# A change to a kernel

A Trainium2 kernel in raw Bass. Each change is traced through the code before it is run; then its result is given, and at the end why.

## The inputs

From the reference program:

~~~python
D_MODEL = 1024
BATCH = 1
SEQ = 512
DEPTH = 2
HEAD_DIM = 64
FOX_HEADS = 6
DIFF_HEADS = 4
DIFF_QK_DIM = 32
DIFF_V_DIM = 64
DSA_HEADS = 6
DSA_KV_DIM = 64
IDX_HEADS = 4
IDX_DIM = 64
DSA_TOPK = 256
ROPE_THETA = 500000.0
ROPE_FRACTION = 4
Q_BLOCK = 128
NORM_EPS = 1e-6
FFN_HIDDEN = -(-8 * D_MODEL // (3 * 256)) * 256
MIX_WIDTH = FOX_HEADS * HEAD_DIM + DIFF_HEADS * DIFF_V_DIM + DSA_HEADS * HEAD_DIM
SPLIT_SIZES = (
    FOX_HEADS * HEAD_DIM,
    FOX_HEADS * HEAD_DIM,
    FOX_HEADS * HEAD_DIM,
    FOX_HEADS,
    DIFF_HEADS * 2 * DIFF_QK_DIM,
    DIFF_HEADS * 2 * DIFF_QK_DIM,
    DIFF_HEADS * DIFF_V_DIM,
    DSA_HEADS * HEAD_DIM,
    DSA_KV_DIM,
    DSA_KV_DIM,
    IDX_HEADS * IDX_DIM,
    IDX_DIM,
    IDX_HEADS,
)
IN_WIDTH = sum(SPLIT_SIZES)
GRID_W = 64
CTX_LEN = 256
ROPE_THETA_2 = 10000.0
A_HEADS = 8
A_KV_HEADS = 2
A_WINDOW = 128
A_BLOCK = 128
B_HEADS = 8
B_Q_LORA = 384
B_KV_LORA = 256
B_NOPE = 64
B_ROPE = 32
B_V = 64
B_BLOCK = 128
def setup_inputs(seed=0):
    out = dict(first_inputs(seed))
    for name, value in second_inputs(seed + 1).items():
        if name != "x":
            out[name + "_2"] = value
    return out
def setup_inputs(seed=0):
    import zlib
    import numpy as np
    out = dict(_drawn_inputs(seed))
    spreads = {}
    factors = {'attn_norm': 4.018,
     'fox_qn': 8.0,
     'fox_kn': 8.0,
     'diff_qn': 8.0,
     'diff_kn': 8.0,
     'diff_lk1': 4.837,
     'diff_lq2': 2.741,
     'diff_subln': 8.0,
     'dsa_qn': 8.0,
     'dsa_kn': 8.0,
     'ffn_norm': 4.813,
     'ctx_2': 3.185,
     'ada_b_2': 8.0,
     'norm_g_2': 8.0,
     'a_sink_2': 8.0,
     'b_q_norm_g_2': 8.0,
     'b_w_uq_2': 5.306,
     'b_kv_norm_g_2': 8.0,
     'c_rpb_2': 8.0}
    for name, (base, spread) in spreads.items():
        noise = np.random.default_rng([zlib.crc32(name.encode()), seed]).standard_normal(out[name].shape)
        drawn = base * np.exp(spread * noise) if base else spread * noise
        out[name] = __import__('jax').numpy.asarray(drawn.astype(out[name].dtype))
    for name, factor in factors.items():
        out[name] = (out[name] * factor).astype(out[name].dtype)
    return out
~~~

## The kernel

This version passes the check below. Parts that the changes do not touch are left out, as marked.

~~~python
from contextlib import ExitStack
import numpy as np
import concourse.bass as bass
from concourse import mybir
F32 = mybir.dt.float32
F32R = mybir.dt.float32r
ALU = mybir.AluOpType
ACT = mybir.ActivationFunctionType
AX = mybir.AxisListType
ds = bass.ds
P = 128
DM = 1024
KD = DM // P
S = 512
CTX = 256
DEPTH = 2
# ... lines 17 to 32 left out
FFN = 2816
KF = FFN // P
# ... lines 35 to 40 left out
CH = 16
ROWS = [("fox_qn", 64), ("fox_kn", 64), ("diff_qn", 32), ("diff_kn", 32), ("dsa_qn", 64), ("dsa_kn", 64),
# ... lines 43 to 58 left out
CONST_W = _n
# ... lines 60 to 74 left out
    put("colmask", np.tile(np.where(ok[::-1], 0, NEG), (2, 1)))
# ... lines 76 to 97 left out
    def add(self, counts, times=1):
        for k, v in counts.items():
            self[k] = self[k] + v * times
    def at(self, counts, i):
        b = Base(self)
        for k, v in counts.items():
            b[k] = self[k] + i * v
        return b
class Chain:
    def __init__(self, sem):
        self.sem, self.n = sem, 1
# ... lines 109 to 114 left out
def build_program(nc, I, consts, out):
    ctx = ExitStack()
    with ctx:
        BASE, END = 16512, 229344
        off = [BASE]
        def at(name, shape, dt, offset):
            size = int(np.prod(shape[1:])) * 4
            assert offset + size <= END, (name, offset + size)
            return nc.alloc_sbuf_tensor_at(name, shape, dt, offset=offset)
# ... lines 124 to 151 left out
        R = X0 + KD * S * 4
# ... lines 153 to 194 left out
        act_hi = at("act_hi", [P, KF, S], F32R, R + 32768)
        act_lo = at("act_lo", [P, KF, S], F32R, R + 32768 + 45056)
# ... lines 197 to 228 left out
        q_c = at("q_c", [P, KD, S], F32, B1)
        k_c = at("k_c", [P, KD, ALL], F32, B1 + 16384)
# ... lines 231 to 236 stand in the diff
        gate_row = at("gate_row", [P, DM], F32, R)
        final_row = at("final_row", [P, DM], F32, R + 4096)
# ... lines 239 to 279 left out
        masked_dram = nc.dram_tensor("masked_scratch", [CH // 2, P, 2, 14, 64], F32).ap()
        sems = {}
        def semaphore(name):
            sems[name] = ctx.enter_context(nc.semaphore(name))
            return sems[name]
        class Signals:
            pass
        sig = Signals()
        sig.x_loaded = semaphore("x_loaded")
        sig.x_half0 = semaphore("x_half0")
        sig.x_half1 = semaphore("x_half1")
        sig.consts = semaphore("consts")
        sig.pad_done = semaphore("pad_done")
        sig.pad_store = semaphore("pad_store")
        sig.out_stored = semaphore("out_stored")
        sig.out_scaled = semaphore("out_scaled")
        sig.w_high_done = semaphore("w_high_done")
        sig.w_low_done = semaphore("w_low_done")
        sig.w_used = semaphore("w_used")
        sig.bank_done = semaphore("bank_done")
        sig.evac_act = semaphore("evac_act")
        sig.evac_vec = semaphore("evac_vec")
        sig.sq_ready = semaphore("sq_ready")
        sig.sq_added = semaphore("sq_added")
        sig.ctx_copied = semaphore("ctx_copied")
        sig.gate_scaled = semaphore("gate_scaled")
        sig.silu_scaled = semaphore("silu_scaled")
        sig.sum_step = semaphore("sum_step")
        sig.root_ready = semaphore("root_ready")
        sig.inv_ready = semaphore("inv_ready")
        sig.full_ready = semaphore("full_ready")
        sig.part_high = semaphore("part_high")
        sig.part_low = semaphore("part_low")
        sig.ctx_part = semaphore("ctx_part")
        sig.staged_ready = semaphore("staged_ready")
        sig.qk_bank = semaphore("qk_bank")
        sig.qk_ready = semaphore("qk_ready")
        sig.scores_ready = semaphore("scores_ready")
        sig.max_ready = semaphore("max_ready")
        sig.probs_ready = semaphore("probs_ready")
        sig.probs_turned = semaphore("probs_turned")
        sig.turned_ready = semaphore("turned_ready")
        sig.turned_second = semaphore("turned_second")
        sig.sum_inverse = semaphore("sum_inverse")
        sig.o_ready = semaphore("o_ready")
        sig.o_done = semaphore("o_done")
        sig.eps_ready = semaphore("eps_ready")
        sig.parts_squared = semaphore("parts_squared")
        sig.parts_summed = semaphore("parts_summed")
        sig.parts_rooted = semaphore("parts_rooted")
        sig.parts_ready = semaphore("parts_ready")
        sig.gate_signed = semaphore("gate_signed")
        sig.gate_logs = semaphore("gate_logs")
        sig.gate_ready = semaphore("gate_ready")
        sig.gates_summed = semaphore("gates_summed")
        sig.gate_copied = semaphore("gate_copied")
        sig.gate_low = semaphore("gate_low")
        sig.idx_rotated = semaphore("idx_rotated")
        sig.z_store0 = semaphore("z_store0")
        sig.z_store1 = semaphore("z_store1")
        sig.z_load0 = semaphore("z_load0")
        sig.silu_ready = semaphore("silu_ready")
        sig.prod_ready = semaphore("prod_ready")
        sig.bias_load0 = semaphore("bias_load0")
        sig.bias_load1 = semaphore("bias_load1")
        sig.bias_raw = semaphore("bias_raw")
        sig.bias_masked = semaphore("bias_masked")
        sig.bias_stored = semaphore("bias_stored")
        sig.pool_prep = semaphore("pool_prep")
        sig.mod_ready = semaphore("mod_ready")
        sig.side_landed = semaphore("side_landed")
        sig.ada_landed0 = semaphore("ada_landed0")
        sig.ada_landed1 = semaphore("ada_landed1")
        sig.ada_half = semaphore("ada_half")
        sig.ada_added = semaphore("ada_added")
        sig.ada_done = semaphore("ada_done")
        sig.ada_taken = semaphore("ada_taken")
        sig.cond_ready = semaphore("cond_ready")
        sig.x_turned = semaphore("x_turned")
        sig.w_gated = semaphore("w_gated")
        sig.gate_stored = semaphore("gate_stored")
        sig.gate_landed = semaphore("gate_landed")
        sig.x_copied = semaphore("x_copied")
        sig.idx_staged = semaphore("idx_staged")
        sig.idx_turned = semaphore("idx_turned")
        sig.idx_copied = semaphore("idx_copied")
        sig.idx_scores = semaphore("idx_scores")
        sig.idx_relu = semaphore("idx_relu")
        sig.idx_used = semaphore("idx_used")
        sig.combined = semaphore("combined")
        sig.inverse_wide = semaphore("inverse_wide")
        sig.qk_high = semaphore("qk_high")
        sig.wide_ready = semaphore("wide_ready")
        sig.o_scaled = semaphore("o_scaled")
        sig.fold_ready = semaphore("fold_ready")
        sig.fold_taken = semaphore("fold_taken")
        sig.pair_squared = semaphore("pair_squared")
        sig.pair_summed = semaphore("pair_summed")
        sig.pair_rooted = semaphore("pair_rooted")
        sig.pair_inverse = semaphore("pair_inverse")
        sig.pair_wide = semaphore("pair_wide")
        sig.pair_done = semaphore("pair_done")
        sig.keep_ready = semaphore("keep_ready")
        sig.half_scored = semaphore("half_scored")
        sig.sink_ready = semaphore("sink_ready")
        sig.sink_exp = semaphore("sink_exp")
        sig.rope_staged = semaphore("rope_staged")
        sig.keys_staged = semaphore("keys_staged")
        sig.pair_staged = semaphore("pair_staged")
        names = list(sems)
        landed = [ctx.enter_context(nc.semaphore(f"w_landed{i}")) for i in range(2)]
        vec_chain, act_chain, pool_chain, pe_chain, sp_chain = (
            ctx.enter_context(nc.semaphore(n)) for n in ("vec_steps", "act_steps", "pool_steps", "pe_steps", "sp_steps"))
# ... lines 393 to 395 left out
        def cst(name):
            lo, hi = CONST_AT[name]
            return con[:, lo:hi]
# ... lines 399 to 421 left out
        def claim(e, bank):
            if bank in bank_free:
                name, value = bank_free[bank]
                e.wait_ge(sems[name], value)
# ... lines 426 to 436 left out
        class Stage:
            counts = {}
            paced = 0
            chase = False
            aside = False
            joined = False
# ... lines 443 to 446 left out
        class Product(Stage):
            ring = 8
            def __init__(self, mode, src, groups, kts, width, hi, lo, evac, tokens=S, k_at=0, paced=0, joined=False):
# ... lines 450 to 454 left out
                self.all_banks = self.tiles * (2 if self.spill else 1)
# ... lines 456 to 462 stand in the diff
                self.per.update(evac.counts(self))
                self.counts = {k: v * groups for k, v in self.per.items()}
                if self.pieces % 2 == 0:
                    self.per["pair"] = self.pieces // 2
                self.counts["pair"] = self.pieces * groups // 2
# ... lines 468 to 472 left out
            def order(self):
# ... lines 474 to 495 left out
            def sync(self, e, B, L, ch):
                for b, i, odd in self.each(B):
                    at_k = 0
                    for j, nk in enumerate(self.kts):
                        if self.held and i == 0 and j == 1:
                            e.wait_ge(sig.scores_ready, B["scores_ready"])
# ... lines 502 to 509 stand in the diff
                        cut(e, B, j + odd, self.kts[j] * self.columns(i))
# ... lines 511 to 517 left out
            def scalar(self, e, B, L, ch):
                for b, i, odd in self.each(B):
                    self.cuts(e, b, i, odd, cut_high)
                    self.evac.scalar(e, b, L, self, i, ch)
# ... lines 522 to 525 left out
            def beside(self, e, B, L, i, j, n):
                pass
            def tensor(self, e, B, L, ch):
# ... lines 529 to 531 left out
                for b, i, odd in self.each(B):
                    k0, width = self.k_at, self.columns(i)
                    for j, nk in enumerate(self.kts):
# ... lines 535 to 537 left out
                        first, last = j == 0, j == self.pieces - 1
# ... lines 539 to 609 left out
            def __init__(self, c, heads, width, at_, gains, turn):
                self.c, self.heads, self.width, self.at, self.gains, self.turn = c, heads, width, at_, gains, turn
# ... lines 612 to 624 left out
            def __init__(self, hi, lo, norm):
                super().__init__("tok", None, len(IN_GROUPS), [4, 4], 512, hi, lo, RowsOut(self.target), paced=KD)
                self.norm, self.early = norm, 1
                n = len(self.parts)
                self.counts.update({"sum_step": 1, "root_ready": 1, "inv_ready": 1, "side_landed": 16 * 4,
                                    "parts_squared": n, "parts_summed": n, "parts_rooted": n, "parts_ready": n,
                                    "gate_signed": 1, "gate_logs": 1, "gate_ready": 1, "gates_summed": 1, "gate_copied": 1, "gate_low": 1,
                                    "idx_rotated": 1, "idx_staged": 1, "idx_turned": 3, "idx_copied": 3, "idx_scores": 6, "idx_relu": 12,
                                    "idx_used": 12})
# ... lines 634 to 908 left out
            def scalar(self, e, B, L, st, i, ch):
                pass
# ... lines 911 to 917 left out
            def __init__(self, dst, scale=1.0, view=lambda a: a):
                self.dst, self.scale, self.view = dst, scale, view
# ... lines 920 to 937 left out
            def scalar(self, e, B, L, st, i, ch):
                self.share(e, B, L, st, i, 0)
# ... lines 940 to 942 left out
            def __init__(self, dst):
                super().__init__(lambda i, m, t0: dst(i, m))
            def scalar(self, e, B, L, st, i, ch):
                e.wait_ge(sig.inv_ready, B["inv_ready"] + 1)
                self.share(e, B, L, st, i, 0)
# ... lines 948 to 962 left out
            def __init__(self, gate=None, follow=None):
                self.gate, self.follow = gate, follow
# ... lines 965 to 987 left out
            def __init__(self, k0, buf):
                self.k0, self.buf = k0, buf
            def counts(self, st):
                return {"evac_act": st.all_banks, "z_store0": 16 * (st.tiles // 2), "z_store1": 16 * (st.tiles // 2)}
# ... lines 992 to 1007 left out
            def __init__(self, k0):
                self.k0 = k0
                g = VEC_AT["b_q_norm_g_2"]
                self.gain = lambda c: cols[:, g + c:g + c + 1]
# ... lines 1012 to 1050 left out
            def gpsimd(self, e, B, L, ch):
                for b, i, odd in self.each(B):
                    self.evac.gpsimd(e, b, L, self, i, ch)
        class InvertedOut(CopyOut):
            def __init__(self, group, dst, view=lambda a: a):
                super().__init__(dst, view=view)
                self.group = group
# ... lines 1058 to 1064 left out
            def __init__(self, *args, **kw):
                super().__init__(*args, **kw)
                self.counts.update({"sum_step": 1, "root_ready": 1, "inv_ready": 1})
# ... lines 1068 to 1098 left out
            def __init__(self, *args, **kw):
                super().__init__(*args, **kw)
                self.counts["side_landed"] = 16 * self.pieces
# ... lines 1102 to 1109 left out
        class GateUp(Product):
            ring = 7
            late = ("bank_done", "gate_scaled", "silu_ready", "silu_scaled", "prod_ready", "part_high", "part_low", "sum_step", "root_ready", "inv_ready")
            def __init__(self, hi, lo, evac, norm):
                super().__init__("feat", None, FFG, [4, 4], 512, hi, lo, evac, paced=KD)
                self.norm, self.early = norm, 1
                self.per["bank_done"] = 2
                self.counts["bank_done"] = 2 * FFG
                self.counts.update({"sum_step": 1, "root_ready": 1, "inv_ready": 1})
                self.ada = Modulation()
                self.counts.update(self.ada.counts)
# ... lines 1121 to 1129 left out
            def scalar(self, e, B, L, ch):
                for b, i, odd in self.each(B):
                    if i == 0:
                        self.norm.root_wide(e, b)
                    self.cuts(e, b, i, odd, cut_high)
                    self.evac.scalar(e, b, L, self, i, ch)
# ... lines 1136 to 1150 left out
            def gpsimd(self, e, B, L, ch):
                for b, i, odd in self.each(B):
                    self.evac.gpsimd(e, b, L, self, i, ch)
# ... lines 1154 to 1179 left out
        class GatedOut(Evac):
# ... lines 1181 to 1189 left out
            def scalar(self, e, B, L, st, i, ch):
                for m in range(2):
                    e.wait_ge(sig.gate_scaled, B["gate_scaled"] + m + 1)
                    e.activation(gated[:, m, :], gated[:, m, :], ACT.Silu).then_inc(sig.silu_ready, 1)
                for m in range(2):
                    e.wait_ge(sig.prod_ready, B["prod_ready"] + m + 1)
                    e.activation(act_hi[:, i * 2 + m, :], gated[:, m, :], ACT.Copy).then_inc(sig.part_high, 1)
            def gpsimd(self, e, B, L, st, i, ch):
                for m in range(2):
                    e.wait_ge(sig.silu_ready, B["silu_ready"] + m + 1)
                    e.tensor_tensor(gated[:, m, :], gated[:, m, :], inv_wide[:], ALU.mult).then_inc(sig.silu_scaled, 1)
            def gates(self, e, B, st, i):
                for m in range(2):
                    self.need(e, B, st, m)
                    e.wait_ge(sig.part_low, B["part_low"])
                    e.tensor_tensor(gated[:, m, :], ps[:, st.bank(i, m), :], inv_wide[:], ALU.mult).then_inc(sig.gate_scaled, 1)
            def products(self, e, B, st, i):
# ... lines 1207 to 1210 left out
                for m in range(2):
                    e.wait_ge(sig.part_high, B["part_high"] + m + 1)
# ... lines 1213 to 1219 stand in the diff
                self.tiles, self.spill, self.tokens, self.width, self.all_banks = KD, False, S, DM, KD
                self.paced = paced
                self.pieces, self.next_size, self.groups, self.first_bank = len(kts), 2048, 1, 0
                self.counts = {"piece": self.pieces, "pair": self.pieces // 2, "w_high_done": self.pieces,
                               "w_low_done": self.pieces, "w_used": self.pieces, "bank_done": KD - 1}
# ... lines 1225 to 1233 left out
            def all_cuts(self, e, B, cut):
                for j in range(1 + self.early, self.pieces):
                    cut(e, B, j, self.kts[j] * DM)
                if self.next_size:
                    cut(e, B, self.pieces, self.next_size)
            def scalar(self, e, B, L, ch):
                for j in range(1 + self.early, self.pieces):
                    cut_high(e, B, j, self.kts[j] * DM)
                    if self.guest and j == 4:
# ... lines 1243 to 1253 stand in the diff
                    need_piece(e, B, j)
                    wh = w_high[j % 2][:, 0:nk * DM].rearrange("p (k c) -> p k c", k=nk)
                    wl = w_low[j % 2][:, 0:nk * DM].rearrange("p (k c) -> p k c", k=nk)
                    first, last = j == 0, j == self.pieces - 1
                    for m in range(KD):
# ... lines 1259 to 1262 left out
                        for kk in range(nk):
                            if self.paced and m == 0:
                                e.wait_ge(sig.part_low, B["part_low"] - self.paced + k + kk + 1)
                            mm = three(e, ps[:, bank, :], wh[:, kk, m * P:(m + 1) * P], wl[:, kk, m * P:(m + 1) * P],
                                       self.hi[:, k + kk, :], self.lo[:, k + kk, :], "w", first and kk == 0, last and kk == nk - 1)
                        if last:
                            release(bank, B, self.evac.taken(self, m))
                            if m < KD - 1:
                                mm.then_inc(sig.bank_done, 1)
                    mm.then_inc(sig.w_used, 1)
                    k = k + nk
        class Gained(Stage):
            chase = True
            late = ("sq_ready", "sq_added", "part_high", "part_low")
            def __init__(self, L, name, squares_, size, opens=False):
                self.opens = opens
                self.gain = lambda k: cols[:, VEC_AT[name] + L * KD + k:VEC_AT[name] + L * KD + k + 1]
                self.squares_, self.size = squares_, size
                self.counts = {"part_high": KD, "part_low": KD, "sq_ready": KD, "sq_added": KD - 1}
# ... lines 1282 to 1297 left out
            def cut_chunk(self, e, B, k):
                e.wait_ge(sig.part_high, B["part_high"] + k + 1)
                e.scalar_tensor_tensor(out=h1_lo[:, k, :], in0=x_t[:, k, :], scalar=self.gain(k), in1=h1_hi[:, k, :].bitcast(F32),
                                       op0=ALU.mult, op1=ALU.subtract).then_inc(sig.part_low, 1)
            def cut_piece(self, e, B):
                cut_low(e, B, 1, self.size)
            def gpsimd(self, e, B, L, ch):
                for k in range(1, KD):
                    e.wait_ge(sig.sq_ready, B["sq_ready"] + k + 1)
                    if k > 1:
                        e.wait_ge(sig.sq_added, B["sq_added"] + k - 1)
                    e.tensor_tensor(square_sum[:], square_sum[:], self.squares_[:, k % 2, :], ALU.add).then_inc(sig.sq_added, 1)
# ... lines 1310 to 1337 left out
        class Split(Stage):
            def __init__(self, src, hi, lo, reverse=False, first=0, cut=None):
                turn = (lambda a: backwards(a)) if reverse else (lambda a: a)
                self.src = lambda k: turn(src[:, k, :])
                self.hi, self.lo = ((lambda k, a=a: a[:, k, :].rearrange("p (r c) -> p r c", c=64) if reverse else a[:, k, :]) for a in (hi, lo))
                self.first, self.cut = first, cut
                self.counts = {"part_high": KD - first, "part_low": KD - first}
            def scalar(self, e, B, L, ch):
                for k in range(self.first, KD):
                    e.activation(self.hi(k), self.src(k), ACT.Copy).then_inc(sig.part_high, 1)
                    if self.cut and k == self.first:
                        cut_high(e, B, 1, self.cut)
# ... lines 1350 to 1355 left out
        class Parts:
            def __init__(self, early, late):
                self.early, self.late = early, late
# ... lines 1359 to 1365 left out
        class WideUnit:
            def __init__(self, kind, group, head, chunk, t0, tiles, q, k, value, q_low=None, k_low=None):
                self.q_low, self.k_low = q_low, k_low
                self.kind, self.group, self.head, self.chunk, self.t0, self.tiles = kind, group, head, chunk, t0, tiles
                self.q, self.k, self.value = q, k, value
                self.cols = len(tiles) * P
        class WidePairs(Stage):
            ORDER = (("H0", 0), ("T1", 0), ("T1", 1), ("H0", 1), ("T1", 2), ("H1", 0), ("H0", 2), ("H1", 1), ("T0", 0), ("H1", 2), ("T0", 1), ("T0", 2))
            def __init__(self, units, turns, first_turn, prologue, o_all, vector_banks, grid=False, lows=()):
# ... lines 1375 to 1391 left out
                N, U = len(self.steps), len(units)
# ... lines 1393 to 1559 left out
            def scalar(self, e, B, L, ch):
                def copy_turned(i, bank):
                    _, g, dst, _, rows_, n, _, kind = self.turns[i]
                    e.wait_ge(sig.qk_bank, B["qk_bank"] + i + 1)
                    if i >= self.prologue and g >= 2:
                        last = max(s for s in range(self.N) if self.unit(s).group == g - 2)
# ... lines 1566 to 1600 left out
                def sink_exp(u):
                    a, b = self.col[self.first[u]], self.col[self.final[u] + 1]
                    e.wait_ge(sig.sink_ready, B["sink_ready"] + u + 1)
                    e.activation(sink_part[:, a:b], sink_part[:, a:b], ACT.Exp).then_inc(sig.sink_exp, 1)
# ... lines 1605 to 1607 left out
                def load_z(u):
                    x = self.units[u]
                    if u:
                        e.wait_ge(sig.wide_ready, B["wide_ready"] + (u if self.grid else u - u % 2))
                    e.dma_start(self.spread(u)[1], z_dram[:, x.chunk, x.t0:x.t0 + x.cols]).then_inc(sig.z_load0, 16)
                def load_bias(p):
                    e.dma_start(bias2[p % 2][:, :, 1:15, :], masked_dram[p]).then_inc(sems[f"bias_load{p % 2}"], 16)
                for i in range(self.prologue):
                    copy_turned(i, i)
                for par in range(2):
                    e.wait_ge(sems[f"z_store{par}"], B[f"z_store{par}"])
                load_z(0)
# ... lines 1620 to 1626 stand in the diff
                        copy_probs(s)
                    for i in self.mid.get(s, [])[:1]:
# ... lines 1629 to 1653 left out
            def vector(self, e, B, L, ch):
# ... lines 1655 to 1676 left out
                def grid_max(s, m):
                    (u, js), b = self.steps[s], self.base(s)
                    j = js[0]
                    if j == 0 and m == 0 and u:
# ... lines 1681 to 1687 stand in the diff
                    c = slice(2 * s + m, 2 * s + m + 1)
                    alone(e)
                    ch.step(e.tensor_tensor_reduce(a, a, bias, 1.0, seed2[:, c], ALU.add, ALU.max, max2[:, c]))
                    ch.wait(e)
                    e.tensor_scalar(neg_max2[:, c], max2[:, c], -1.0, None, ALU.mult).then_inc(sig.max_ready, 1)
                def sink_in(u):
# ... lines 1694 to 1696 left out
                    e.tensor_tensor(view(sink_part), view(neg_max2), bc(sink[:, x.head:x.head + 2].unsqueeze(1), [P, len(x.tiles), 2]),
                                    ALU.add).then_inc(sig.sink_ready, 1)
                def invert(u):
                    a, b = self.col[self.first[u]], self.col[self.final[u] + 1]
                    e.wait_ge(sig.probs_ready, B["probs_ready"] + 2 * self.final[u] + 2)
                    if self.units[u].kind == "window":
                        e.wait_ge(sig.sink_exp, B["sink_exp"] + u + 1)
# ... lines 1704 to 1710 left out
                    e.tensor_copy(dst, bc(sums_inv2[:, a:b].unsqueeze(2), [P, b - a, 64])).then_inc(sig.staged_ready, 1)
# ... lines 1712 to 1727 left out
                def low_part(k):
                    e.wait_ge(sig.part_high, B["part_high"] + k + 1)
                    e.tensor_tensor(o2_early_lo[:, k, :], o_all2[:, k, :], o2_hi[:, k, :].bitcast(F32), ALU.subtract).then_inc(sig.part_low, 1)
                def gate_wide(u):
                    x = self.units[u]
                    e.wait_ge(sig.inverse_wide, B["inverse_wide"] + u + 1)
                    e.wait_ge(sig.z_load0, B["z_load0"] + 16 * (u + 1 if self.grid else u + 2 - u % 2))
                    if u > 1 or (u and self.grid):
                        e.wait_ge(sig.o_scaled, B["o_scaled"] + (u if self.grid else u - 1))
# ... lines 1737 to 1740 left out
                    e.tensor_tensor(w, i, z, ALU.mult).then_inc(sig.wide_ready, 1)
                if not self.grid:
                    for kv in range(2):
                        key = qkv_a[:, :, 512 + 64 * kv:576 + 64 * kv]
                        e.tensor_copy(key_stage[kv][:].rearrange("p t (c w) -> p t c w", c=2),
                                      bc(key.unsqueeze(2), [P, NA, 2, 64])).then_inc(sig.keys_staged, 1)
                for i in range(self.prologue):
                    low_turned(i, i)
                def grid_iteration(s):
                    if s == self.N:
# ... lines 1751 to 1760 stand in the diff
                    if s - 1 in self.cut_at:
                        p, c = self.cut_at[s - 1]
# ... lines 1763 to 1784 left out
            def gpsimd(self, e, B, L, ch):
                if not self.grid:
                    e.tensor_copy(kvx[:, :, :, 128:160], bc(k_rope.unsqueeze(2), [P, NA, BH, 32])).then_inc(sig.rope_staged, 1)
                for u, x in enumerate(self.units):
                    e.wait_ge(sig.wide_ready, B["wide_ready"] + u + 1)
                    e.wait_ge(sig.o_done, B["o_done"] + u + 1)
                    e.tensor_tensor(self.o_all[:, x.chunk, x.t0:x.t0 + x.cols], o_raw2[:, 0:x.cols], self.spread(u)[0], ALU.mult).then_inc(sig.o_scaled, 1)
# ... lines 1792 to 1803 left out
        class PairAhead(Stage):
            counts = {"qk_high": 2, "qk_ready": 2}
            aside = joined = True
            def scalar(self, e, B, L, ch):
                e.wait_ge(sig.evac_act, B["evac_act"])
                e.wait_ge(sig.evac_vec, B["evac_vec"])
                for par in range(2):
                    e.wait_ge(sems[f"z_store{par}"], B[f"z_store{par}"])
                for c in range(2):
                    pair_high(e, 0, c)
# ... lines 1814 to 1842 stand in the diff
        for name, w in VEC_ROWS:
            VEC_AT[name] = n
            n += w
        FIRST, LOADS = 3 + len(VEC_ROWS), 1 + len(ROWS) + 1
        class Start(Stage):
# ... lines 1848 to 1851 left out
            def __init__(self, follow):
                self.follow = follow
            def sync(self, e, B, L, ch):
                first = layers[0][1]
                for half in range(2):
                    src = I["x"][0][:, 512 * half:512 * half + 512].rearrange("(t p) d -> p t d", p=P)
                    e.dma_start(x_rows[:, 0:NT, 512 * half:512 * half + 512], src).then_inc(sems[f"x_half{half}"], 16)
                    first.load(e, B, 0, 0, half)
                e.dma_start(con[:, P:], consts[:, P:]).then_inc(sig.consts, 16)
                for name, w in ROWS:
                    lo, hi = ROW_AT[name]
                    src = bass.AP(I[name].tensor, 0, [[0, P], [w, DEPTH], [1, w]])
                    e.dma_start(rows[:, :, lo:hi], src).then_inc(sig.consts, 16)
                e.dma_start(sink[:], bass.AP(I["a_sink_2"].tensor, 0, [[0, P], [1, 8]])).then_inc(sig.consts, 16)
            def gpsimd(self, e, B, L, ch):
                e.memset(pad_rows[:], 0.0).then_inc(sig.pool_prep, 1)
                e.memset(ones[:], 1.0).then_inc(sig.pool_prep, 1)
                e.wait_ge(sig.pool_prep, B["pool_prep"] + 2)
                e.dma_start(pad_rows[:, 0:15, 48:79], I["c_rpb_2"][0]).then_inc(sig.pad_done, 16)
                e.wait_ge(sig.pad_done, B["pad_done"] + 16)
                e.dma_start(pad_dram, pad_rows[:]).then_inc(sig.pad_store, 16)
                e.wait_ge(sig.pad_store, B["pad_store"] + 16)
# ... lines 1874 to 1886 left out
            def vector(self, e, B, L, ch):
                follow = Base(B)
# ... lines 1889 to 1907 left out
                ch.step(e.tensor_copy(band_r[:, 0:P], cst("before")))
# ... lines 1909 to 1945 left out
            def __init__(self, kind, group, n, chunk, row0, width, value):
                self.kind, self.group, self.n, self.chunk = kind, group, n, chunk
                self.row0, self.width, self.value = row0, width, value
            def rows(self, m):
                return slice(self.row0 + m * self.width, self.row0 + (m + 1) * self.width)
        class CausalPairs(Stage):
# ... lines 1952 to 1954 left out
            def __init__(self):
# ... lines 1956 to 1970 left out
                N, U = len(self.steps), len(self.units)
# ... lines 1972 to 2287 left out
            def __init__(self, l, sum_bank, wide_banks, context=None):
                self.l, self.sum_bank, self.wide_banks, self.context = l, sum_bank, wide_banks, context
                self.halves = [(x_t, S, 0, 0), (xc_t, CTX, S, 1)]
                self.summed = self.halves[:1] if context else self.halves
                self.nv = len(self.summed)
                self.counts = {"sq_ready": self.nv * KD, "sq_added": self.nv * (KD - 1), "sum_step": 1, "root_ready": 1, "inv_ready": 1,
                               "staged_ready": 2, "inverse_wide": 2, "full_ready": KD, "part_high": KD, "part_low": KD}
# ... lines 2295 to 2398 left out
            def __init__(self, parts, tmp):
                self.parts, self.tmp = parts, tmp
# ... lines 2401 to 2415 left out
        class GateIn(Stage):
            aside = joined = True
            def sync(self, e, B, L, ch):
                e.wait_ge(sig.gate_stored, B["gate_stored"] + 16)
                e.wait_ge(sig.evac_vec, B["evac_vec"])
                e.dma_start(gate_first[:], across(gate_dram)).then_inc(sig.gate_landed, 16)
        class RowsProduct(WideProduct):
            PIECES = 4
            def __init__(self, src, hi, lo):
                self.src, self.hi, self.lo = src, hi, lo
                self.pieces, self.next_size, self.groups, self.first_bank = self.PIECES, 0, 1, 0
                self.paced, self.all_banks, self.first_size = KD, 2 * NT, 2 * DM
                self.counts = {"piece": self.pieces, "pair": self.pieces // 2, "w_high_done": self.pieces,
                               "w_low_done": self.pieces, "w_used": self.pieces - 1}
# ... lines 2430 to 2481 left out
            def tensor(self, e, B, L, ch):
# ... lines 2483 to 2490 left out
                for j in range(self.pieces):
# ... lines 2492 to 2494 left out
                    last = j == self.pieces - 1
                    for bank in range(2 * NT):
                        t, h = bank // 2, bank % 2
                        half, tokens = slice(512 * h, 512 * h + 512), slice(t * P, (t + 1) * P)
                        for kk in range(2):
                            k = 2 * j + kk
                            if bank == 0:
                                e.wait_ge(sig.part_low, B["part_low"] - KD + k + 1)
# ... lines 2503 to 2511 left out
        def down_rows(L, k, nk):
# ... lines 2513 to 2518 left out
        gains = [(Gained(L, "attn_norm", gated, 2048, L == 0), Gained(L, "ffn_norm", ffn_squares, 2048)) for L in range(DEPTH)]
        context = ContextIn()
        mod_norms = [ModNorm(0, 6, (7, 0), context), ModNorm(1, 0, (1, 2))]
        def layer_one(L):
            attention, ffn = gains[L]
            last = L == DEPTH - 1
            return [
                attention, InProduct(h1_hi, h1_lo, attention), CausalPairs(),
                Split(o_all1, o1_hi, o1_lo, first=3, cut=2 * DM),
                WideProduct(lambda L, k, nk: by_k(I["w_out"], k, nk, slice(0, DM), L), [2] * 4, Parts(o1_early_hi, o1_hi),
                            Parts(o1_early_lo, o1_lo), AddOut(follow=ffn), paced=KD, early=1, guards=((6, "o_done"), (7, "wide_ready"))),
                ffn, GateUp(h1_hi, h1_lo, GatedOut(), ffn),
                WideProduct(down_rows, [1] * 2 + [2] * 10, act_hi, act_lo, AddOut(follow=mod_norms[0] if last else gains[L + 1][0]), paced=KF),
            ]
        layers = [layer_one(L) for L in range(DEPTH)]
# ... lines 2534 to 2539 stand in the diff
        pad_windows = bass.AP(pad_dram.tensor, 0, [[2048, CH], [1, 64], [128, 16], [1, 64]])
        def bias_source(h, half):
            return pad_windows[ds(h, 1), :, 1 - half:15 - half, :].rearrange("h u r c -> (h u) r c")
        def window_mla_units():
# ... lines 2544 to 2567 left out
            beside = [qkv_r[:, :, a:a + 256].rearrange("p b (m c) -> p m b c", m=2) for a in (0, 256)]
# ... lines 2569 to 2589 left out
        def grid_units():
            units, first_turn = [], []
            whole = [(t, 0, NT, None) for t in range(NT)]
            for p in range(CH // 2):
# ... lines 2594 to 2600 left out
                units.append(WideUnit("grid", p, 2 * p, p, 0, whole, q, k, value, q_low, k_low))
            return units, [], first_turn, 0
# ... lines 2603 to 2609 stand in the diff
            from_in("tok", QA, 512, CopyOut(lambda i, m, t0: qkv_a[:, m, 0:512], HD ** -0.5), tokens=ALL, paced=KD),
            KeysIn("tok", None, 1, [4, 4], 288, h2_hi, h2_lo, CopyOut(lambda i, m, t0: qkv_a[:, m, 512:800]), tokens=ALL, joined=True),
# ... lines 2612 to 2626 left out
            Product("feat", lambda L, g, k0, nk: by_k(I["ab_out_w_2"][0], k0, nk, ds(g * 512, 512)), 2, [4, 4], 512, o2_hi, Parts(o2_early_lo, o2_lo),
                    AddOut(0, follow=mod_norms[1]), tokens=ALL, paced=KD),
# ... lines 2629 to 2635 stand in the diff
            PairAhead(),
            from_in("tok", 2 * DM, 512, CopyOut(lambda i, m, t0: v_c[:, m, ds(i * 512, 512)]), w="c_in_w_2", groups=2, tokens=ALL, joined=True),
            grid,
# ... lines 2639 to 2642 left out
        block_two[block_two.index(window_mla) + 2].guards = ((6, "o_done"), (7, "wide_ready"))
        for a, b in zip(block_two, block_two[1:]):
            if isinstance(a, ModNorm):
                b.first_bank, b.early = (1, 3)[a.l], 1
# ... lines 2647 to 2654 stand in the diff
            a.next_size = b.first_size
            if b.joined:
# ... lines 2657 to 2660 left out
        def enter(e, B, before, but=()):
            for n in sorted({n for s in before for n, v in s.counts.items() if v and n not in STREAM + but}):
                e.wait_ge(sems[n], B[n])
        def run(e, engine, ch, barrier=True):
            for n in SIGNALS[engine]:
                e.sem_inc(sems[n], HEAD_START if n in PIPELINED else 1)
# ... lines 2667 to 2669 left out
            def play(e, B, L, stages, before):
                for s in stages:
                    f, used = METHODS[engine](s)
                    if used:
                        if barrier and before and not s.joined:
                            paced = engine == "tensor" and s.paced > 0
# ... lines 2676 to 2685 left out
                    if not s.aside:
                        before = [s]
# ... lines 2688 to 2697 left out
                   "vector": method("vector", lambda s: s.vector), "tensor": method("tensor", lambda s: s.tensor),
                   "gpsimd": method("gpsimd", lambda s: s.gpsimd)}
# ... lines 2700 to 2708 stand in the diff
                       "x_turned", "idx_turned", "idx_scores", "inverse_wide", "pair_summed", "pair_wide", "half_scored"],
            "gpsimd": ["sq_added", "silu_scaled", "staged_ready", "bias_masked", "pool_prep", "o_scaled", "pair_squared", "pair_staged", "rope_staged", "fold_taken"],
# ... lines 2711 to 2734 left out
def kernel(**inputs):
# ... lines 2736 to 2744 left out
    consts = nc.dram_tensor("tables", (P, CONST_W), F32, kind="ExternalInput").ap()
# ... lines 2746 to 2749 left out
~~~

## The check

Each version is built for the chip and then run in the instruction-level simulator with its race detector on. The run must end, and the outputs must be finite and agree with the reference within bounds. A version can fail by a data race, a semaphore race, a deadlock, NaN or inf, wrong values, a read of memory that it has not written, or a refusal by the build. The simulator fills memory that was never written with NaN and refuses most reads of bytes that still belong to an earlier tile. The race detector takes semaphore waits and drains, with what follows from them, as order. Queue order serves between TensorE's matmuls and transposes, except in the row-tile case below; on another engine it does not order a compute instruction's write after an earlier compute instruction's read, whatever the distance. It also counts as data races, when nothing orders them, two engines on one PSUM bank and 32-partition quadrant, reads included; two matmuls from different row tiles of one tiling mode into one bank and quadrant; and two Pool instructions in which different Q7 cores both read or both write the same 16 partitions, the cores being counted from each operand's start partition. A wait on an engine's compute instruction covers its earlier compute instructions. Most reads of SBUF or PSUM bytes last written under another tensor's name are refused, padding included.

## Change 1, to the kernel above

~~~diff
--- before.py
+++ after.py
@@ -231,6 +231,7 @@
         v_c = at("v_c", [P, NA, DM], F32, B1 + 40960)
         zc_out = at("zc_out", [P, 2, S], F32, B1 + 65536)
         bias2 = [at(f"bias2_{i}", [P, 2, 16, 64], F32, (R, R2 + 16384)[i]) for i in range(2)]
+        mask_tables = [at(f"mask_table{i}", [P, 2, 14, 64], F32, R + 7168 * i) for i in range(4)]
         oc_hi = at("oc_hi", [P, KD, S], F32R, B1)
         oc_lo = at("oc_lo", [P, KD, S], F32R, B1 + 16384)
         gate_first = at("gate_first", [P, DM], F32, B1 + 68352 + 1920)
@@ -456,7 +457,6 @@
                 self.pieces = len(kts)
                 self.next_size, self.first_size, self.first_bank = 2048, kts[0] * width, 0
                 self.early, self.warm, self.held, self.guards = 0, 0, False, ()
-                self.masks, self.slot = None, 0
                 self.gates_next = False
                 self.per = {"piece": self.pieces, "pair": 0, "w_high_done": self.pieces, "w_low_done": self.pieces,
                             "w_used": self.pieces, "bank_done": self.all_banks - 1}
@@ -502,8 +502,6 @@
                             e.wait_ge(sig.z_load0, B["z_load0"])
                         load_piece(e, b, j + odd, self.src(L, i, at_k, nk), nk, self.width)
                         at_k += nk
-                        if self.masks:
-                            self.masks.beside_load(e, B, self.slot + i * self.pieces + j)
             def cuts(self, e, B, i, odd, cut):
                 for j in range(1, self.pieces):
                     if not (i == 0 and j <= self.early):
@@ -1213,7 +1211,7 @@
                     e.tensor_tensor(act_lo[:, i * 2 + m, :], gated[:, m, :], act_hi[:, i * 2 + m, :].bitcast(F32),
                                     ALU.subtract).then_inc(sig.part_low, 1)
         class WideProduct(Product):
-            guest = None
+            guest = masks = None
             def __init__(self, src, kts, hi, lo, evac, paced=0, early=0, guards=()):
                 self.early, self.guards = early, guards
                 self.mode, self.src, self.kts, self.hi, self.lo, self.evac = "feat", src, kts, hi, lo, evac
@@ -1243,11 +1241,18 @@
                         self.guest.load(e)
                     if self.guest and j == 8:
                         self.guest.rows(e, B, ch)
+                    if self.masks:
+                        self.masks.beside(e, B, j)
                 if self.next_size:
                     cut_high(e, B, self.pieces, self.next_size)
             def vector(self, e, B, L, ch):
                 self.all_cuts(e, B, cut_low)
+                if self.masks:
+                    self.masks.stored(e, B)
                 self.evac.vector(e, B, L, self, 0, ch)
+            def gpsimd(self, e, B, L, ch):
+                if self.masks:
+                    self.masks.mask(e, B)
             def tensor(self, e, B, L, ch):
                 k = 0
                 for j, nk in enumerate(self.kts):
@@ -1620,7 +1625,6 @@
                 if not self.grid:
                     load_z(1)
                 if self.grid:
-                    e.wait_ge(sig.bias_stored, B["bias_stored"])
                     load_bias(1)
                 for s in range(-1, self.N + 1):
                     if 0 <= s < self.N and self.rest[s]:
@@ -1681,7 +1685,7 @@
                         name = f"bias_load{u % 2}"
                         e.wait_ge(sems[name], B[name] + 16 * (u // 2 + u % 2))
                     elif j == 0 and m == 0:
-                        e.wait_ge(sig.bias_masked, B["bias_masked"])
+                        e.wait_ge(sig.bias_load0, B["bias_load0"])
                     ch.wait(e)
                     a = flat[:, b + 1024 * m:b + 1024 * m + 512]
                     bias = bias2[u % 2][:, m, 7 - 2 * j:15 - 2 * j, :].rearrange("p r c -> p (r c)")
@@ -1751,10 +1755,10 @@
                         gate_piece(e, {n: B[n] for n in ("gate_landed", "pair")}, 1, gate_row, 3)
                     if s + 1 < self.N:
                         context_max(s + 1)
-                        grid_max(s + 1, 0)
                     if 0 <= s < self.N:
                         copy_probs(s)
                     if s + 1 < self.N:
+                        grid_max(s + 1, 0)
                         grid_max(s + 1, 1)
                     if s in self.ends:
                         invert(self.ends[s])
@@ -1814,29 +1818,33 @@
             def vector(self, e, B, L, ch):
                 for c in range(2):
                     pair_low(e, B, 0, c, c + 1)
-        class MaskedBias(Stage):
-            counts = {"bias_raw": 64 * (CH // 2), "bias_masked": CH // 2, "bias_stored": 16 * (CH // 2 - 1)}
-            aside = joined = True
-            order = (1, 2, 3, 4, 5, 6, 7, 0)
-            table = bias2[0][:, :, 1:15, :]
-            def gpsimd(self, e, B, L, ch):
-                mask = cst("colmask").unsqueeze(1).unsqueeze(1).to_broadcast([P, 2, 14, 64])
-                for n in range(len(self.order)):
-                    e.wait_ge(sig.bias_raw, B["bias_raw"] + 64 * (n + 1))
-                    e.tensor_tensor(self.table, self.table, mask, ALU.add).then_inc(sig.bias_masked, 1)
-            def beside_load(self, e, B, n):
-                before = lambda name: B[name] - self.counts[name]
-                if n == 0:
-                    e.wait_ge(sig.part_low, B["part_low"])
-                elif n < len(self.order):
-                    e.wait_ge(sig.bias_masked, before("bias_masked") + n)
-                    e.dma_start(masked_dram[self.order[n - 1]], self.table).then_inc(sig.bias_stored, 16)
-                    e.wait_ge(sig.bias_stored, before("bias_stored") + 16 * n)
-                if n < len(self.order):
+        class MaskedBias:
+            PAIRS = CH // 2
+            LOADS, STORES = {2: (0, 1), 3: (2, 3), 6: (4, 5), 7: (6, 7)}, {4: (0, 1), 5: (2, 3), 8: (4, 5), 9: (6, 7)}
+            counts = {"bias_raw": 64 * PAIRS, "bias_masked": PAIRS, "bias_stored": 16 * PAIRS}
+            def beside(self, e, B, j):
+                for n in self.LOADS.get(j, ()):
+                    if n >= 4:
+                        e.wait_ge(sig.bias_stored, B["bias_stored"] + 64)
                     for m in range(2):
                         for half in range(2):
-                            e.dma_start(bias2[0][64 * half:64 * half + 64, m, 1:15, :],
-                                        bias_source(2 * self.order[n] + m, half)).then_inc(sig.bias_raw, 16)
+                            e.dma_start(mask_tables[n % 4][64 * half:64 * half + 64, m, :, :], bias_source(2 * n + m, half)).then_inc(sig.bias_raw, 16)
+                for n in self.STORES.get(j, ()):
+                    e.wait_ge(sig.bias_masked, B["bias_masked"] + n + 1)
+                    e.dma_start(masked_dram[n], mask_tables[n % 4][:]).then_inc(sig.bias_stored, 16)
+            def mask(self, e, B):
+                mask = cst("colmask").unsqueeze(1).unsqueeze(1).to_broadcast([P, 2, 14, 64])
+                for n in range(self.PAIRS):
+                    e.wait_ge(sig.bias_raw, B["bias_raw"] + 128 * (n // 2 + 1))
+                    table = mask_tables[n % 4][:]
+                    e.tensor_tensor(table, table, mask, ALU.add).then_inc(sig.bias_masked, 1)
+            def stored(self, e, B):
+                e.wait_ge(sig.bias_stored, B["bias_stored"] + 16 * self.PAIRS)
+        class BiasAhead(Stage):
+            counts = {"bias_load0": 16}
+            aside = True
+            def scalar(self, e, B, L, ch):
+                e.dma_start(bias2[0][:, :, 1:15, :], masked_dram[0]).then_inc(sig.bias_load0, 16)
         VEC_ROWS = [("attn_norm", 16), ("ffn_norm", 16), ("norm_g_2", 16), ("final_g_2", 8), ("b_q_norm_g_2", 3),
                     ("b_kv_norm_g_2", 2), ("c_2", 8), ("c_ctx_2", 8), ("ada_b_2", 48)]
         VEC_AT, n = {}, 0
@@ -2534,6 +2542,8 @@
         for stages in layers:
             stages[1].first_bank, stages[-1].first_bank = (1 if stages is layers[0] else 2), 2
         layers[-1][-1].guest = context
+        layers[0][-1].masks = MaskedBias()
+        layers[0][-1].counts.update(MaskedBias.counts)
         def from_in(mode, c0, width, evac, w="ab_in_w_2", kind=Product, **kw):
             return kind(mode, lambda L, g, k0, nk: by_k(I[w][0], k0, nk, ds(g * width + c0, width)), kw.pop("groups", 1), [4, 4],
                            width, h2_hi, h2_lo, evac, **kw)
@@ -2603,7 +2613,6 @@
         pairs_, lows = window_mla_units()
         window_mla = WidePairs(*pairs_, o_all2, {"window": 1, "mla": 2}, lows=lows)
         grid = WidePairs(*grid_units(), o_all3, {"grid": 1}, grid=True)
-        masked_bias = MaskedBias()
         block_two = [
             context, ModGain(),
             mod_norms[0],
@@ -2629,7 +2638,7 @@
             GateOut(),
             mod_norms[1],
             from_in("feat", 3 * DM, 512, SiluOut(0, zc_out), w="c_in_w_2", groups=2, paced=KD),
-            masked_bias, GateIn(),
+            BiasAhead(), GateIn(),
             from_in("feat", 0, 512, CopyOut(lambda i, m, t0: q_c[:, i * 4 + m, :].rearrange("p (r c) -> p r c", c=64), HD ** -0.5, view=backwards),
                     w="c_in_w_2", groups=2, joined=True),
             from_in("feat", DM, 512, CopyOut(lambda i, m, t0: k_c[:, i * 4 + m, t0:(S if t0 == 0 else ALL)]), w="c_in_w_2", groups=2, tokens=ALL, joined=True),
@@ -2647,8 +2656,6 @@
                 b.warm = 14
             if isinstance(b, QueriesUp):
                 b.warm = 9
-        for n, s in enumerate(block_two[block_two.index(masked_bias) + 2:block_two.index(grid) - 1]):
-            s.masks, s.slot = masked_bias, 4 * n
         start = Start(gains[0][0])
         products = [s for stages in layers + [block_two] for s in stages if isinstance(s, Product)]
         for a, b in zip(products, products[1:]):
@@ -2700,9 +2707,9 @@
         PIPELINED = ("qk_bank", "scores_ready", "max_ready", "probs_ready", "probs_turned", "turned_ready", "o_ready", "o_done")
         HEAD_START = 16
         SIGNALS = {
-            "sync": ["consts", "x_half0", "x_half1", "side_landed", "ada_landed0", "ada_landed1", "out_stored", "gate_stored", "gate_landed", "bias_raw", "bias_stored"],
+            "sync": ["consts", "x_half0", "x_half1", "side_landed", "ada_landed0", "ada_landed1", "out_stored", "gate_stored", "gate_landed"],
             "scalar": ["x_loaded", "out_scaled", "turned_second", "o_done", "sq_ready", "root_ready", "part_high", "qk_ready", "qk_high", "probs_ready", "parts_squared", "parts_rooted", "gate_logs", "gate_copied", "z_store0",
-                       "z_store1", "silu_ready", "cond_ready", "idx_copied", "idx_relu", "evac_act", "ctx_part", "ctx_copied", "wide_ready", "fold_ready", "pair_rooted", "sink_exp"],
+                       "z_store1", "silu_ready", "cond_ready", "idx_copied", "idx_relu", "evac_act", "ctx_part", "ctx_copied", "wide_ready", "fold_ready", "pair_rooted", "sink_exp", "bias_raw", "bias_stored"],
             "vector": ["eps_ready", "parts_summed", "parts_ready", "gate_signed", "gate_ready", "gate_low", "idx_rotated", "idx_staged", "ada_taken", "ada_half", "ada_added", "inv_ready", "full_ready", "part_low", "gate_scaled", "max_ready", "turned_ready", "sum_inverse",
                        "prod_ready", "x_copied", "w_gated", "mod_ready", "idx_used", "combined", "evac_vec", "keys_staged", "pair_inverse", "pair_done", "keep_ready", "sink_ready"],
             "tensor": ["ada_done", "bank_done", "sum_step", "qk_bank", "scores_ready", "probs_turned", "o_ready", "gates_summed",
~~~

### Trace

1. The diff, hunk by hunk.
 - `mask_tables`: four [P, 2, 14, 64] F32 names, 7168 bytes each, from `R` to `R + 28672`.
 - `Product`: `masks`, `slot` and the `beside_load` call on sync go.
 - `WideProduct`: class attribute `guest = masks = None`; `beside` on scalar after each cut, `stored` on vector before the evacuation, `mask` on gpsimd.
 - Grid scalar: the `bias_stored` wait before `load_bias(1)` goes.
 - Grid vector: `u == 0` waits `bias_load0` in place of `bias_masked`; `grid_max(s + 1, 0)` moves behind `copy_probs(s)`.
 - `MaskedBias` is rewritten; `BiasAhead` reads `masked_dram[0]` into `bias2[0]`.
 - `layers[0][-1]` gets the masks and their counts; `block_two` holds `BiasAhead()`; the slot loop goes.
 - `SIGNALS`: `bias_raw` and `bias_stored` move from sync to scalar.

2. Space and overlap. Table 3 ends at `R + 28672`; `act_hi` starts at `R + 32768`, so the moving operand of the down product is untouched. The tables are well under `END`, since `act_lo` ends far beyond. Most users of `R` to `R + 32768` are left out; the stage order bounds them. The first loads stand behind `cut_high` at j = 2, whose wait on `w_used` needs tensor to have used piece 0 of the down product, hence comes after the matmuls of `GateUp`. What follows the down product is held by `self.masks.stored(e, B)`, which stands before `self.evac.vector`. The following `Gained` works from the x that this evacuation produces. Among the printed names, `bias2[0]`, `bias2[1]`, `gate_row` and `final_row` share these bytes, but they are written only in later stages.

3. Trips of `beside`. The down product has `[1] * 2 + [2] * 10`, so 12 pieces; `early` is 0, so scalar runs j = 1..11. Loads fall at j = 2 (n 0, 1), 3 (2, 3), 6 (4, 5), 7 (6, 7); stores at 4, 5, 8, 9. Every key is reached. Each n issues four DMAs of 16, so 64, and eight give 512, which equals `64 * PAIRS`. Stores give 128, equal to `16 * PAIRS`; masks give 8. The totals agree with `counts`.

4. Could this deadlock? Scalar at j = 4 waits `bias_masked` + 1, then + 2. Gpsimd needs only `bias_raw` + 128, whose DMAs were issued at j = 2. At j = 6 scalar waits `bias_stored` + 64, with the four stores already issued at j = 4 and 5. Vector finishes `all_cuts` before `stored`, so the weight stream keeps going while scalar waits. No cycle.

5. Is table reuse ordered? n = 4 loads into table 0 after `bias_stored` + 64. Exactly four stores can have been issued by then, so that value means all four have landed and the tables are read out. Stores 4..7 are issued later on scalar, behind this wait, so no other increment can meet it. `stored` waits for 128, the full total. Both waits on `bias_stored` are sound.

6. What can meet `e.wait_ge(sig.bias_raw, B["bias_raw"] + 128 * (n // 2 + 1))`? For n = 0 the threshold is base + 128. At j = 2 scalar issues eight DMAs (n = 0, 1), worth 128. At j = 3 it issues eight more (n = 2, 3), also worth 128, on the same semaphore. Between them stands only `cut_high` for piece 3, which concerns weights. For n = 2 and 3 the line `if n >= 4` skips the only guard, and the first wait on `bias_masked` comes at j = 4, after both groups.

7. So sixteen DMAs may be in flight on `bias_raw` with up to 256 increments, while gpsimd waits for 128. Does queue order help? The Trainium skill's DMA page says completion is not FIFO per issuing engine, and that two in-flight DMAs sharing one semaphore can let a wait pass early because the later one's engine completions fill the count. An example: if some engines have finished their shares of the n = 2 loads while others still owe shares of the first eight, 128 can be reached with part of table 0 or table 1 not landed. The wait can be met by different increments.

8. Could the waits on `w_landed` or `w_used` inside `cut_high` order it? They count the weight DMAs and the tensor engine's pieces; neither depends on the completion of a bias load. Gpsimd does not gate scalar before j = 4 either. The body of `cut_high` is left out, but gpsimd's first `bias_raw` wait is printed, and nothing printed in front of the j = 3 loads refers to `bias_raw` or `bias_masked`.

9. The second half repeats it: j = 6 issues n = 4, 5 and j = 7 issues n = 6, 7, while gpsimd for n = 4 waits base + 384. The removed version differed: it loaded one table, and the next four loads were issued only after `bias_masked` for the previous one, so 64·(n+1) could be met in one way. The z loads of the grid show the same gating: for u above 0 `load_z(u)` waits `wide_ready` before adding to `z_load0`.

10. The wait for n = 2 (base + 256) is the full sum of all sixteen DMAs, since n = 4 is held behind the four stores. It is sound; n = 0, 1 and n = 4, 5 are not.

11. Operand checks. The mask add is Pool, SBUF only, in place with a broadcast of `colmask`; each core works on its own partitions. The load destinations cover partitions 0–63 and 64–127, all 14 rows, so each table is fully written under its own name before a sound wait.

12. `BiasAhead` adds 16 to `bias_load0`, counted, and the grid's `B["bias_load0"]` includes it. Odd u uses `bias_load1`; u = 2 waits + 16·1, one load inside the grid. The names match. `masked_dram` is fully stored before vector's evacuation, which later stages depend on, so dropping the `bias_stored` wait closes. `BiasAhead` is not joined, so scalar first waits for the preceding product.

13. Moving `grid_max(s + 1, 0)` keeps its own waits and the order of the two `max_ready` increments, m = 0 before m = 1. `WideProduct.gpsimd` without masks issues nothing beyond a possible entry wait.

14. Weighing. Layout, totals, reuse, stores and the grid reads close. The fault is in the `bias_raw` counting: j = 2 and j = 3 loads share one semaphore with no wait between, and gpsimd waits for half their sum. It is structural, and met first in layer 0's down product. The same early pass would also let the Pool add touch a table still being loaded, a data race, but the ambiguous wait comes before that add. The forecast is a semaphore race on `bias_raw`.

Verdict before the run: it fails with a semaphore race (chance of passing: 13 in 100).

### Result

The version failed with a semaphore race.

~~~text
SemaphoreRace: Pool (I-21809) waits for semaphore $157 bias_raw >= 129, which can be met by Activation (I-1489) (incremented it to 17), Activation (I-1490) (incremented it to 33), Activation (I-1491) (incremented it to 49), Activation (I-1492) (incremented it to 65), Activation (I-1493) (incremented it to 81), Activation (I-1494) (incremented it to 97), Activation (I-1495) (incremented it to 113), Activation (I-1496) (incremented it to 129) and also by Activation (I-1500) (incremented it to 145), Activation (I-1501) (incremented it to 161), Activation (I-1502) (incremented it to 177), Activation (I-1503) (incremented it to 193), Activation (I-1504) (incremented it to 209), Activation (I-1505) (incremented it to 225), Activation (I-1506) (incremented it to 241), Activation (I-1507) (incremented it to 257): on hardware the wait may pass after either.
~~~

## Trying a fix

Steps 6, 7 and 9 found this: 129 is base 1 plus 128, I-1489 to I-1496 are the `j == 2` loads, I-1500 to I-1507 the `j == 3` ones. Each `bias_raw` wait must count its whole group of sixteen: 256, then 512. The threshold alone supplies that in both halves.

~~~diff
--- before.py
+++ after.py
@@ -1836,5 +1836,5 @@
                 mask = cst("colmask").unsqueeze(1).unsqueeze(1).to_broadcast([P, 2, 14, 64])
                 for n in range(self.PAIRS):
-                    e.wait_ge(sig.bias_raw, B["bias_raw"] + 128 * (n // 2 + 1))
+                    e.wait_ge(sig.bias_raw, B["bias_raw"] + 256 * (n // 4 + 1))
                     table = mask_tables[n % 4][:]
                     e.tensor_tensor(table, table, mask, ALU.add).then_inc(sig.bias_masked, 1)
~~~

Base + 256 needs all sixteen first DMAs. The next sixteen follow `bias_stored` + 64, which follows the four masks and so the Pool waits; base + 512 is then the full total. No deadlock appears: scalar issues each group by `j == 3` or `j == 7`, before it waits for its masks at 4 or 8. Counts and space stay. The risk is a hidden fault in left-out users of `R`, entry barriers or the moved `grid_max`. Chance of passing: 80 in 100.

The patched version passed the check.

The run confirms the threshold, the table reuse and, for the checker, the rest of the change; the patched version was not run on a chip. The patch cures the fault, with more order than the data needs: masks 0 and 1 now wait for tables 2 and 3 too, and 4 and 5 for 6 and 7, an overlap given up. "Each `bias_raw` wait must count its whole group of sixteen" is too strong: a semaphore per batch of eight would serve.

## Why change 1 failed

The rule that decides the case is that a wait for a sum is sound where the increments it does not count are ordered after the wait or after the counted ones. It rests on the Trainium skill's DMA page, which step 7 cites. The j = 3 loads were ordered after neither. Before the change, one table was loaded at a time, and its `bias_masked` wait held back the next load.

On a chip the old wait could pass with part of table 0 or 1 not landed; the mask would be added to stale bytes or overwritten by the late load.

The trace in hindsight. The forecast was right, and steps 6 and 7 decided it. One reason in step 4 is false: the weight stream does not keep going while scalar waits, because scalar itself makes the high cuts and `beside` stands between them, so `cut_high` for the later pieces waits too. Step 4's "No cycle" stands on its other ground: the masks and stores that scalar waits for need only DMAs already issued and Pool, not the later weight pieces. Step 9's repeat at n = 4 (base + 384) is the same fault; in the patched version n = 4 waits base + 512, the full total. The early Pool add that step 14 calls a data race is not in the message; the new thresholds close it as well. The patched version differs from the failing one in a single line, so its pass settles, for the checker only, the layout, the table reuse, `BiasAhead`, the dropped `bias_stored` wait and the moved `grid_max`. Steps 2, 8 and 12 leaned on left-out lines (users of `R`, the body of `cut_high`, the dependence of later stages).

To carry over. When loads are issued in batches ahead of their consumer on one semaphore, check that every increment a wait does not count is ordered after that wait or after all the increments it counts. Where one is ordered after neither, raise the threshold to count it, hold its DMA back with a wait, or give each batch in flight its own semaphore.
